# A change to a kernel

A Trainium2 kernel in raw Bass. Each change is traced through the code before it is run; then its result is given, and at the end why.

## The inputs

From the reference program:

~~~python
D_MODEL = 1024
BATCH = 1
SEQ = 256
DEPTH = 2
MEM_LEN = 256
XA_HEADS = 4
XA_HEAD_DIM = D_MODEL // XA_HEADS
D_FF = 256 * ((8 * D_MODEL // 3 + 255) // 256)
BRANCH_W = D_MODEL // 2
S5_GROUP = 16
S5_GROUPS = BRANCH_W // S5_GROUP
S5_STATE = 64
LRU_HEADS = 8
LRU_HEAD_DIM = BRANCH_W // LRU_HEADS
LRU_CONV = 4
LRU_C = 8.0
RW_HEAD_DIM = 64
RW_HEADS = BRANCH_W // RW_HEAD_DIM
RW_DECAY_RANK = 64
RW_A_RANK = 64
RW_GATE_RANK = 128
RW_COLS = 3 * BRANCH_W + RW_DECAY_RANK + RW_A_RANK + RW_GATE_RANK
N_BRANCH = 3
IN_COLS = BRANCH_W + 2 * BRANCH_W + RW_COLS + N_BRANCH * D_MODEL
IN_SPLITS = [BRANCH_W, 2 * BRANCH_W, 3 * BRANCH_W, 3 * BRANCH_W + RW_COLS]
RW_SPLITS = [BRANCH_W, 2 * BRANCH_W, 3 * BRANCH_W, 3 * BRANCH_W + RW_DECAY_RANK,
             3 * BRANCH_W + RW_DECAY_RANK + RW_A_RANK]
ALPHA = (2 * DEPTH) ** 0.25
BETA = (8 * DEPTH) ** -0.25
LN_EPS = 1e-5
RW_GN_EPS = 64e-5
kernel_name = "hybrid_s5_rglru_rwkv7_deepnorm_trunk"
~~~

The reference program's inputs, by name, type and shape:

~~~text
x: float32 [1, 256, 1024]
mem: float32 [1, 256, 1024]
ffn1_wg: float32 [2, 1024, 2816]
ffn1_wu: float32 [2, 1024, 2816]
ffn1_wd: float32 [2, 2816, 1024]
ln1_g: float32 [2, 1024]
ln1_b: float32 [2, 1024]
w_in: float32 [2, 1024, 6400]
s5_lam_re: float32 [2, 32, 64]
s5_lam_im: float32 [2, 32, 64]
s5_log_dt: float32 [2, 32]
s5_b_re: float32 [2, 32, 64, 16]
s5_b_im: float32 [2, 32, 64, 16]
s5_c_re: float32 [2, 32, 16, 64]
s5_c_im: float32 [2, 32, 16, 64]
s5_d: float32 [2, 512]
s5_glu_w1: float32 [2, 512, 1024]
s5_glu_w2: float32 [2, 512, 1024]
lru_conv_w: float32 [2, 4, 512]
lru_conv_b: float32 [2, 512]
lru_wa: float32 [2, 8, 64, 64]
lru_ba: float32 [2, 512]
lru_wx: float32 [2, 8, 64, 64]
lru_bx: float32 [2, 512]
lru_lambda: float32 [2, 512]
lru_w_out: float32 [2, 512, 1024]
rw_mu: float32 [2, 1792]
rw_w0: float32 [2, 512]
rw_w_up: float32 [2, 64, 512]
rw_a0: float32 [2, 512]
rw_a_up: float32 [2, 64, 512]
rw_g_up: float32 [2, 128, 512]
rw_k_k: float32 [2, 512]
rw_k_a: float32 [2, 512]
rw_r_k: float32 [2, 8, 64]
rw_ln_g: float32 [2, 512]
rw_ln_b: float32 [2, 512]
rw_w_out: float32 [2, 512, 1024]
mix_w_out: float32 [2, 1024, 1024]
ln2_g: float32 [2, 1024]
ln2_b: float32 [2, 1024]
xa_wq: float32 [2, 1024, 1024]
xa_wkv: float32 [2, 1024, 2048]
xa_wo: float32 [2, 1024, 1024]
ln3_g: float32 [2, 1024]
ln3_b: float32 [2, 1024]
ffn2_wg: float32 [2, 1024, 2816]
ffn2_wu: float32 [2, 1024, 2816]
ffn2_wd: float32 [2, 2816, 1024]
ln4_g: float32 [2, 1024]
ln4_b: float32 [2, 1024]
~~~

## The kernel

This version passes the check below. Parts that the changes do not touch are left out, as marked.

~~~python
from contextlib import ExitStack
import concourse.bass as bass
import numpy as np
from concourse import mybir
ALU = mybir.AluOpType
ACT = mybir.ActivationFunctionType
AX = mybir.AxisListType
F32 = mybir.dt.float32
F32R = mybir.dt.float32r
P = 128
D = 1024
T = 256
M = 256
L = 2
F = 2816
W = 512
NF = F // P
ND = D // P
NW = W // P
NT = T // P
# ... lines 21 to 29 left out
ALPHA = (2 * L) ** 0.25
# ... lines 31 to 33 left out
SPLIT = 3
PIECE = 1024
# ... lines 36 to 46 left out
ROWS_B = [(f"ln{n}_{x}", ND) for n in range(4) for x in "gb"]
CONST = [("ident", P), ("heads", P), ("maskG", P), ("strictT", C), ("off1T", C)] + \
# ... lines 49 to 51 left out
    at, where = start, {}
# ... lines 53 to 56 left out
CCOL, NCONST = columns(CONST)
PCOL_A, NA = columns(ROWS_A)
PCOL_B, NB = columns(ROWS_B, P)
def constants():
# ... lines 61 to 66 left out
    put("ident", p == j)
# ... lines 68 to 80 left out
    put("cols", np.array([np.pi / 2, 1e-12, GN_EPS, -0.5, LN_EPS / ALPHA ** 2, 1.0, 0.0, 0.0], np.float32)[None, :])
    return c
def ffn_items(i):
    out = []
    for j in range(NF // 2):
# ... lines 86 to 92 left out
    return out + [(f"d{i}", NF // 2 - 1)]
def plan():
# ... lines 95 to 98 left out
    mid += [("mix", j) for j in range(4)] + [("v", 2), ("v", 3)]
    zs = [zs[0], ("k0", 0)] + zs[1:6] + [("s5o", 0)] + zs[6:8] + [("s5o", 1)] + zs[8:10] + [("s5o", 2)] + zs[10:] + [("s5o", 3)]
    out = ffn_items(0) + [("bT", 0)] + zs + mid + [("q", j) for j in range(4)] + [("attn", h) for h in range(XH)]
    return out + [("wo", j) for j in range(4)] + ffn_items(1)
BANKS_OF = {"rowsT": 1, "memT": 4, "cT": 2, "bT": 4, "k0": 1, "s5o": 1, "g0": 2, "u0": 2, "g1": 2, "u1": 2, "z": 1, "gate": 1, "w1": 2, "w2": 2,
            "lru": 2, "rw": 2, "k": 1, "v": 1, "q": 1, "attn": 1}
NOT_WEIGHTS = ("attn", "rowsT", "cT", "bT", "k0", "s5o", "memT")
PLAN = plan()
WIDE = ("g0", "u0", "g1", "u1")
PIECES = [(kind, j, m) for kind, j in PLAN if kind not in NOT_WEIGHTS for m in range(2)]
# ... lines 109 to 120 stand in the diff
ROTA = [(x, b) for x in PLAN for b in range(BANKS_OF.get(x[0], 0))]
ROTA_AT = {x: n for n, x in enumerate(ROTA)}
ZORD = [x[1] for x in PLAN if x[0] == "z"]
def trunk(nc, io, consts, out):
    with ExitStack() as ctx:
# ... lines 126 to 136 left out
        def sem(name, n=None):
            s = nc.alloc_semaphore(name)
            per_layer[s.name] = n
            return s
        def at(s, n):
            return s, layer[0] * per_layer[s.name] + n
        raw, raw_at = sb("ring_raw", RAW * PIECE)
        ring_lo = nc.alloc_sbuf_tensor_at("ring_lo", [P, RAW * PIECE], F32R, offset=raw_at)
        ring_hi, _ = sb("ring_hi", SPLIT * PIECE, F32R)
        xtok_t, _ = sb("x_tok", NT * D)
        xT_t, _ = sb("xT", 2 * ND * T, F32R)
# ... lines 148 to 151 left out
        cst, _ = sb("constants", (NCONST + 7) // 8 * 8)
        pcol, _ = sb("param_columns", 2 * P)
        small, _ = sb("small", 512)
        wgate, _ = sb("lru_gate_weights", 2 * NW * P)
        ups, _ = sb("up_weights", 2 * W)
        bT, _ = sb("s5_b", 2 * NW * P)
        cT, _ = sb("s5_c", 2 * NW * P)
# ... lines 159 to 175 left out
        ident = const("ident")
# ... lines 177 to 180 left out
        xT = [view(xT_t, i * ND * T, ND, T) for i in range(2)]
# ... lines 182 to 241 left out
        xf = view(work, 6144, ND, T)
# ... lines 243 to 275 left out
        banks = [ctx.enter_context(nc.psum_tensor(f"bank{b}", [P, 512], F32)) for b in range(4)]
        upper = ctx.enter_context(nc.psum_tensor("banks4to7", [P, 2048], F32))
# ... lines 278 to 284 left out
        def rota(kind, j, b=0):
            return ROTA_AT[((kind, j), b)] % 4
# ... lines 287 to 297 left out
        s_piece = sem("piece_multiplied", len(PIECES))
        s_hi = sem("weights_hi")
# ... lines 300 to 306 stand in the diff
        s_oh = sem("o_hi", 4)
        s_par = sem("parameters_loaded", 16 * N_PAR_DMA)
# ... lines 309 to 313 left out
        s_sum = sem("ffn_halves_added", 4 * NF)
        s_silu = sem("silu_done", NF)
        s_h = sem("hidden_done", NF)
# ... lines 317 to 321 left out
        s_xha = sem("xT_hi_from_act", 8)
        s_xhd = sem("xT_hi_from_dve", 8)
        s_lnx = sem("ln_normalised_dve", 4)
        s_zuh = sem("zu_rounded", 1)
# ... lines 326 to 333 stand in the diff
        s_p2 = sem("prep_act", 6)
        s_p3 = sem("prep_pool", 6)
# ... lines 336 to 431 left out
        def released(item, b):
            kind, j = item
            if kind in WIDE:
                return s_sum, sum_count(kind, j, b)
            if kind == "rowsT":
                return s_pcol, 1
            if kind == "cT":
                return s_bce, b + 1
            if kind == "bT":
                return s_bce, 2 + b + 1
            if kind == "k0":
                return s_bce, 7
            if kind == "s5o":
                return s_y5d, j + 1
            if kind == "memT":
                return s_memTl, b + 1
            if kind == "z":
                return s_z, ZORD.index(j) + 1
            if kind == "gate":
                return s_gact, j + 1
            if kind == "w2":
                return s_glu, 2 * j + b + 1
            if kind == "w1":
                return s_m, 2 * j + b + 1
            if kind == "lru":
                return s_m, 4 + 2 * j + b + 1
            if kind == "rw":
                return s_m, 8 + 2 * j + b + 1
            if kind == "k":
                return s_kv, j + 1
            if kind == "v":
                return s_kv, 4 + j + 1
            if kind == "q":
                return s_q, j + 1
            if kind == "attn":
                return s_oe, j + 1
            raise KeyError(kind)
# ... lines 469 to 486 left out
        def number(kind, j, m, l=None):
# ... lines 488 to 496 left out
        def split_index(kind, j, m=1, ahead=0, l=None, further=True):
# ... lines 498 to 509 left out
            def mark(self, ins, s):
                ins.then_inc(s, 1)
                self.n[s.name] = self.n.get(s.name, 0) + 1
                return self.n[s.name]
            def then(self, ins, s=None):
                s = s or self.chain
                self.eng.wait_ge(s, self.mark(ins, s))
# ... lines 517 to 558 left out
        def _(sp):
# ... lines 560 to 562 left out
            def piece(l, n):
# ... lines 564 to 569 left out
            for l in range(L):
                if l == 0:
                    for n in range(RAW):
                        piece(0, n)
                    sp.wait_ge(s_zero, 1)
                    matrices = parameter_matrices(0)
                    for n in range(RAW, len(PIECES)):
                        piece(0, n)
# ... lines 578 to 581 left out
                else:
                    params = parameter_rows(l) + parameter_matrices(l)
                    for n in range(len(PIECES)):
                        piece(l, n)
                        for dst, src, s in params[4 * n:4 * n + 4]:
                            sp.dma_start(dst, src).then_inc(s, 16)
            for i, (t, c0, n) in enumerate(LAST_PARTS):
# ... lines 589 to 592 left out
        def _(pe):
            mm = nc.tensor.matmul
            def claim(kind, j, b=0):
                r = ROTA_AT[((kind, j), b)]
                if r >= 4:
                    pe.wait_ge(*at(*released(*ROTA[r - 4])))
                elif layer[0]:
                    s, v = released(*max((x for x in ROTA if ROTA_AT[x] % 4 == r), key=ROTA_AT.get))
                    pe.wait_ge(*at(s, v - per_layer[s.name]))
                return banks[r % 4]
            def take(kind, j, m):
# ... lines 604 to 606 left out
                _, nk, cols = source(0, kind, j, m)
                return [slot(ring_hi, SPLIT_AT[n] % SPLIT, nk, cols), slot(ring_lo, n % RAW, nk, cols)]
            def mm3(o, a, b, first, last, **kw):
                mm(o, a[0], b[0], start=first, stop=False, **kw)
                mm(o, a[0], b[1], start=False, stop=False, **kw)
                return mm(o, a[1], b[0], start=False, stop=last, **kw)
            def half_chunk(kind, j, m, src, ready=None):
                if (kind, j) in PLAIN:
                    n = number(kind, j, m)
                    loaded(pe, n)
                    w, o = slot(raw, n % RAW, NW, 256), claim(kind, j, m)
# ... lines 618 to 621 left out
                elif kind in SQUARE:
                    o, w = claim(kind, j, m), take(kind, j, m)
# ... lines 624 to 627 left out
                elif kind in WIDE:
                    n, o = number(kind, j, m), claim(kind, j, m)
# ... lines 630 to 638 left out
                else:
                    if m == 0:
                        claim(kind, j)
                    o = banks[rota(kind, j)]
                    w = take(kind, j, m)
                    for i, k in enumerate(range(ND) if kind == "k" else (4, 5, 0, 1, 6, 7, 2, 3)):
                        if ready is not None and i % 2 == 0:
# ... lines 646 to 649 left out
            def first_chunk(kind, j, n):
                order, wide = (4, 5, 6, 7, 0, 1, 2, 3), kind in WIDE
                ws, os = [], []
                for m in range(2):
                    if wide or m == 0:
                        o = claim(kind, j, m)
                    os.append((o[:, 0:T], o[:, T:2 * T]) if wide else (o[:, m * T:(m + 1) * T],) * 2)
                    ws.append(take(kind, j, m))
                    for i, k in enumerate(order):
                        if m == 0 and i % 2 == 0:
                            if k < 4:
                                pe.wait_ge(*at(s_xha, 2 * n + k // 2 + 1))
                            else:
                                pe.wait_ge(*at(s_xhd, 2 * n + k // 2 - 1))
                        for w in ws[m]:
                            mm(os[m][0], w[:, k, :], xT[0][:, k, :], start=((wide or m == 0) and i == 0 and w is ws[m][0]),
                               stop=(wide and i == ND - 1 and w is ws[m][1]), skip_group_check=True)
# ... lines 667 to 676 stand in the diff
            def program_start(kind, j):
                order = (4, 5, 6, 7, 0, 1, 2, 3)
                pieces = [number(kind, j, m) for m in range(2)]
                his = [slot(ring_hi, SPLIT_AT[n] % SPLIT, ND, P) for n in pieces]
                os = [claim(kind, j, m) for m in range(2)]
                for m in range(2):
                    pe.wait_ge(s_hi, SPLIT_AT[pieces[m]] + 1)
                    for i, k in enumerate(order):
                        if m == 0 and i % 2 == 0:
                            pe.wait_ge(s_preA if k < 4 else s_preD, k // 2 % 2 + 1)
                        mm(os[m][:, 0:T], his[m][:, k, :], xT[0][:, k, :], start=(i == 0), stop=False,
                           skip_group_check=True)
                for m in range(2):
                    for i, k in enumerate(order):
                        if m == 0 and i % 2 == 0:
                            pe.wait_ge(s_preX, i // 2 + 1)
                        mm(os[m][:, T:2 * T], his[m][:, k, :], xT[1][:, k, :], start=False, stop=(i == ND - 1),
                           skip_group_check=True)
                for m in range(2):
                    lo = take(kind, j, m)[1]
                    for i, k in enumerate(order):
                        last = mm(os[m][:, 0:T], lo[:, k, :], xT[0][:, k, :], start=False, stop=(i == ND - 1),
# ... lines 699 to 703 left out
            def token_piece(kind, j, m, src, first):
                w = take(kind, j, m)
                for t in range(NT):
                    for h in range(2):
                        last = mm3(banks[4 + 2 * t + h][:, :], [x[:, held(kind, j) + m, t * P:(t + 1) * P] for x in src],
                                   [x[:, 0, 512 * h:512 * (h + 1)] for x in w], first and m == 0, False)
                last.then_inc(s_piece, 1)
            def by_token(kind, j, src, first, last_chunk):
                if last_chunk:
                    return token_last(kind, j, src)
                for m in range(2):
                    token_piece(kind, j, m, src, first)
            def token_last(kind, j, src):
                ws = [take(kind, j, m) for m in range(2)]
                for t in range(NT):
                    for h in range(2):
                        for m, w in enumerate(ws):
# ... lines 721 to 726 left out
            def ffn(i):
                for kind, j in ffn_items(i):
                    if kind[0] in "gu":
                        if kind == "g0" and j == 0 and layer[0] == 0:
# ... lines 731 to 733 left out
                        else:
                            by_channel(kind, j, xT)
                    elif kind == "cT":
                        turn_bc("cT", (0, 1))
                    elif kind == "rowsT":
                        o = claim("rowsT", 0)
# ... lines 740 to 742 left out
                        nc.tensor.transpose(o[:, 0:NA], prow[0:NA, 0, :], ident[0:NA, 0:NA])
                        nc.tensor.transpose(o[:, P:P + NB - P], prow[0:NB - P, 1, :], ident[0:NB - P, 0:NB - P])\
                            .then_inc(s_rowsT, 1)
                    else:
                        if j == 0 and (i or layer[0]):
# ... lines 748 to 757 stand in the diff
                    last = turn(0, d)
# ... lines 759 to 770 stand in the diff
                    pe.wait_ge(*at(s_p3, b + 1 + (2 if kind == "bT" else 0)))
                    for t in range(NW):
                        last = nc.tensor.transpose(o[:, t * P:(t + 1) * P], src[:, t, :], ident)
                    last.then_inc(s_bcT, 1)
            def s5_k0():
                o = claim("k0", 0)
                for t in range(NW):
                    for i in range(2):
                        for q in range(4):
                            c = slice(32 * q, 32 * q + 32)
# ... lines 781 to 784 left out
            for t in range(NT):
                pe.wait_ge(s_prex[t], 16)
                for b in (2, 3, 0, 1):
                    for d in (2 * b, 2 * b + 1):
                        last = nc.tensor.transpose(banks[4 + b][:, (d % 2) * T + t * P:(d % 2) * T + (t + 1) * P],
                                                   xtok[:, t, d * P:(d + 1) * P], ident)
                    if t == 1:
                        last.then_inc(s_preT, 1)
            for i in range(15):
                mm(banks[1][:, 0:P], ident, ident, start=True, stop=True)
            for l in range(L):
# ... lines 796 to 798 left out
                ln_turn(0, lambda: turn_bc("bT", (2, 3)))
                zq = list(ZORD)
                def z_chunk():
                    if len(zq) == len(ZORD):
                        first_chunk("z", zq.pop(0), 0)
                    else:
                        by_channel("z", zq.pop(0), xT)
                def s5_in(t):
# ... lines 807 to 812 left out
                    for i in range(2):
                        for j, w in enumerate((bT1, bT)):
                            for q in range(4):
                                r = slice(32 * q, 32 * q + 32)
# ... lines 817 to 820 left out
                def s5_out(t):
# ... lines 822 to 825 left out
                    o = claim("s5o", t)[:, 0:T].rearrange("p (j k) -> p j k", j=2)
                    def term(j, at_k, n, w, c, i, stop=False):
                        for q in range(4):
                            r = slice(32 * q, 32 * q + 32)
# ... lines 830 to 832 left out
                    for q in range(4):
                        r = slice(32 * q, 32 * q + 32)
# ... lines 835 to 847 left out
                for step in (("in", 1), None, ("out", 0), ("in", 2), None, ("out", 1), ("in", 3), None, ("out", 2), None):
                    if step is None or step == ("in", 1):
                        z_chunk()
                        z_chunk()
                    if step is None:
# ... lines 853 to 1030 left out
                for c in range(NC):
# ... lines 1032 to 1071 left out
                    if c >= 1:
                        for h in range(8):
                            t, par = h // 2, h % 2
                            r = slice(C * par, C * par + C)
# ... lines 1076 to 1079 left out
                os = [claim("memT", 0, b) for b in range(4)]
                for b in range(4):
                    for d in (2 * b, 2 * b + 1):
                        for t in range(2):
                            last = nc.tensor.transpose(os[b][:, (d % 2) * M + t * P:(d % 2) * M + (t + 1) * P],
                                                       memtok[:, t, d * P:(d + 1) * P], ident)
# ... lines 1086 to 1090 left out
                def memory_values(j):
                    o = claim("v", j)
# ... lines 1093 to 1114 left out
                for j in range(4):
                    pe.wait_ge(*at(s_ml, j + 1))
                    by_token("mix", j, merged_r, j == 0, j == 3)
                memory_values(2)
                ln_turn(1)
                memory_values(3)
                def scores(h):
# ... lines 1122 to 1124 left out
                    o = claim("attn", h)
# ... lines 1126 to 1130 left out
                def turn_p(h):
                    pe.wait_ge(*at(s_pn, h + 1))
                    for t in range(NT):
                        for m in range(2):
                            last = nc.tensor.transpose(banks[rota("attn", h)][:, m * T + t * P:m * T + (t + 1) * P],
                                                       attn_p[:, h, t, m * P:(m + 1) * P], ident)
# ... lines 1137 to 1145 left out
                by_channel("q", 1, xT)
                scores(0)
                by_channel("q", 2, xT)
                scores(1)
                by_channel("q", 3, xT)
# ... lines 1151 to 1155 left out
                def project(j, m):
                    pe.wait_ge(*at(s_oe, j + 1))
                    token_piece("wo", j, m, oT, j == 0)
# ... lines 1159 to 1166 left out
                project(1, 1)
                project(2, 0)
# ... lines 1169 to 1178 stand in the diff
            def f(o, i, func, **kw):
                return nc.scalar.activation(o, i, func, **kw)
            hi_at = [0]
            def hi_to(kind, j, m=1, ahead=0, l=None, further=True):
                while hi_at[0] <= split_index(kind, j, m, ahead, l, further):
                    i = hi_at[0]
                    if i >= SPLIT:
                        act.wait_ge(s_piece, SPLITS[i - SPLIT] + 1)
                    loaded(act, SPLITS[i])
                    st.mark(f(hi_flat(i), raw_flat(SPLITS[i]), ACT.Copy), s_hi)
                    hi_at[0] += 1
            def normalise(n, t):
                if t == 1:
                    act.wait_ge(*at(s_lnc, n + 1))
                    act.wait_ge(*at(s_lnr, NT * n + 2))
                    x = xtok[:, 1, 0:512]
                    st.mark(f(x, x, ACT.Copy, scale=rstd[1]), s_lnxa)
# ... lines 1196 to 1211 stand in the diff
                act.wait_ge(*at(s_sum, sum_count(f"g{i}", j, 1)))
                st.mark(f(sil[j % 2], sil[j % 2], ACT.Silu), s_silu)
            def hidden_hi(i, j):
                hi_to(f"u{i}", j, 1, ahead=2)
                act.wait_ge(*at(s_h, i * (NF // 2) + j + 1))
# ... lines 1217 to 1220 left out
            def rotation(q, *piece):
                act.wait_ge(*at(s_rot, 4 * q + 1))
                sl = slice(8 * q, 8 * q + 8)
                st.mark(f(sinT[:, sl, :], rot[0], ACT.Sin, scale=float(np.pi)), s_rots)
                hi_to(*piece)
                act.wait_ge(*at(s_rot, 4 * q + 2))
                st.mark(f(cosT[:, sl, :], rot[1], ACT.Sin, scale=-float(np.pi), bias=HALF_PI), s_rots)
            for dst, src, s in parameter_rows(0):
                act.dma_start(dst, src).then_inc(s, 16)
            for b in range(2):
                act.wait_ge(s_preT, 3 + b)
                f(xT[0][:, 2 * b:2 * b + 2, :], bank(4 + b, 2, T), ACT.Copy).then_inc(s_preA, 1)
            for l in range(L):
# ... lines 1234 to 1258 left out
                steps = {2: [prep1], 4: [prep2, prep3], 5: [lambda: rotation(0, "u0", 5, 0)],
                         8: [lambda: rotation(1, "u0", 8, 0)], 9: [lambda: prep_evac("cT", (0, 1))]}
                for j in range(NF // 2):
                    if j in steps:
                        hi_to("g0", j)
                    for g in steps.get(j, ()):
# ... lines 1265 to 1267 left out
                def ln_weights(n):
# ... lines 1269 to 1278 left out
                    for k, x in enumerate("gb"):
                        act.dma_start(lnbc[:, k, :], io[f"ln{n + 1}_{x}"][l].unsqueeze(0).to_broadcast([P, D]))\
                            .then_inc(s_lnw, 16)
                ln_weights(0)
                hi_to("z", ZORD[0], 0, further=False)
                normalise(0, 0)
# ... lines 1285 to 1291 stand in the diff
                dst.update({6 + k: zrw[:, 2 * k:2 * k + 2, 1:] for k in range(7)})
                act.wait_ge(*at(s_bce, 6))
                act.wait_ge(*at(s_rot, 8))
                for j in ZORD:
# ... lines 1296 to 1299 left out
                    if j == ZORD[10]:
# ... lines 1301 to 1303 left out
                    if j == ZORD[0]:
# ... lines 1305 to 1345 left out
                def glu_sigmoid(j, between):
                    for b in range(2):
                        if b:
                            hi_to(*between, further=False)
# ... lines 1350 to 1449 left out
                hi_to("mix", 0)
# ... lines 1451 to 1459 left out
                ln(1)
# ... lines 1461 to 1489 left out
                hi_to("wo", 0, 0)
                q_evac(3)
                hi_to("wo", 0)
# ... lines 1493 to 1497 left out
                hi_to("wo", 1, 0)
                p_evac(2)
                o_hi(1)
                hi_to("wo", 1)
                p_evac(3)
                o_hi(2)
                hi_to("wo", 2, 0)
                o_hi(3)
                ln_weights(2)
                hi_to("g1", 0, 0, further=False)
# ... lines 1508 to 1514 stand in the diff
                ln_weights(3)
                hi_to("d1", NF // 2 - 1, further=False)
                if l + 1 < L:
                    hi_to("g0", 0, 0, l=l + 1, further=False)
# ... lines 1519 to 1525 stand in the diff
        def _(dve):
            st = Steps(dve, c_dve)
# ... lines 1528 to 1530 left out
            def lo_to(kind, j, m=1, ahead=0, l=None, further=True):
                while lo_at[0] <= split_index(kind, j, m, ahead, l, further):
                    i = lo_at[0]
                    if LO_AT[SPLITS[i]][0] == "dve":
                        dve.wait_ge(s_hi, i + 1)
                        n = SPLITS[i]
                        st.mark(tt(lo_flat(n), raw_flat(n), hi_flat(i), ALU.subtract), s_lo["dve"])
                    lo_at[0] += 1
            def ln(n, kind, j, scale, after, within=(), between=(), halfway=()):
                if n in (1, 2):
                    dve.wait_ge(*at(s_xg, 4 * n - 2))
                for t in range(NT):
                    for h in range(2):
                        if t == 0 or h == 0:
                            dve.wait_ge(*at(s_acc, 3 * n + 2 * t + h + 1))
                        else:
                            done_chunk(dve, kind, j)
                        x = xtok[:, t, 512 * h:512 * h + 512]
                        ins = stt(x, banks[4 + 2 * t + h][:, :], scale, x, ALU.mult, ALU.add)
                        if h == 1:
                            st.then(ins, s_lny)
                        else:
                            st.then(ins)
                        st.then(v.bn_stats(stats[t][:, 6 * h:6 * h + 6], x))
                    st.then(v.bn_aggr(mv[t], stats[t]))
                    st.mark(ts(vare[t], mv[t][:, 1:2], LNE, None, ALU.add), s_lnv)
                    if t == 0:
                        for piece in halfway:
                            lo_to(*piece, further=False)
                if n == 3 and layer[0] == L - 1:
                    return
                x = xtok[:, 1, 0:512]
                st.mark(ts(x, x, mv[1][:, 0:1], None, ALU.subtract), s_lnc)
                for piece in within:
                    lo_to(*piece, further=False)
                dve.wait_ge(*at(s_lnr, NT * n + NT))
                x = xtok[:, 1, 512:D]
                st.mark(ts(x, x, mv[1][:, 0:1], rstd[1], ALU.subtract, ALU.mult), s_lnx)
                def affine(o, b):
                    for d in (2 * b, 2 * b + 1):
                        ins = ts(o[:, d, :], bank(4 + b, 2, T)[:, d % 2, :], pc(f"ln{n}_g", d), pc(f"ln{n}_b", d),
                                 ALU.mult, ALU.add)
                    return ins
                for piece in between:
                    lo_to(*piece, further=False)
# ... lines 1576 to 1587 stand in the diff
                ins = v.tensor_reduce(o[:, m * T:(m + 1) * T], x.rearrange("p (a t) -> p t a", a=2), AX.X, ALU.add)
                if kind[0] == "g" or m == 0:
                    return st.mark(ins, s_sum)
                st.then(ins, s_sum)
            def gate_sums(i, j):
                if layer[0] or i * (NF // 2) + j >= 2:
                    dve.wait_ge(*at(s_h, i * (NF // 2) + j - 1))
                add_halves(f"g{i}", j, 0, sil[j % 2])
                add_halves(f"g{i}", j, 1, sil[j % 2])
            def up_sum(i, j, m):
                if m == 0 and (layer[0] or i * (NF // 2) + j >= 2):
                    dve.wait_ge(*at(s_hl, i * (NF // 2) + j - 1))
                add_halves(f"u{i}", j, m, htmp[j % 2])
            def product(i, j):
                dve.wait_ge(*at(s_silu, i * (NF // 2) + j + 1))
# ... lines 1603 to 1626 left out
            for b in (2, 3):
                dve.wait_ge(s_preT, b - 1)
                v.tensor_copy(xT[0][:, 2 * b:2 * b + 2, :], bank(4 + b, 2, T)).then_inc(s_preD, 1)
            for b in (2, 3, 0, 1):
# ... lines 1631 to 1634 left out
                sl = slice(2 * b, 2 * b + 2)
                tt(xT[1][:, sl, :], bank(4 + b, 2, T), xT[0][:, sl, :], ALU.subtract).then_inc(s_preX, 1)
# ... lines 1637 to 1643 left out
            def angle_reduced():
# ... lines 1645 to 1649 left out
                st.then(ts(rnd, rnd, MAGIC, None, ALU.subtract))
# ... lines 1651 to 1662 left out
            def softplus_series(first, end):
                for k in range(first, end, -2):
# ... lines 1665 to 1697 left out
            def factor_imaginary():
# ... lines 1699 to 1701 left out
                st.then(tt(t1, t1, t2, ALU.subtract))
                st.then(tt(fi, t1, den, ALU.mult))
            def factor_next():
                st.then(tt(t1, fr, lbr, ALU.mult))
                st.then(tt(t2, fi, nim, ALU.mult))
                st.then(tt(fr1, t1, t2, ALU.subtract))
# ... lines 1708 to 1710 left out
            def turns_product(q):
                sl = slice(8 * q, 8 * q + 8)
                time = const("time")[:, 0:H].unsqueeze(1).to_broadcast([P, 8, H])
                st.then(tt(rot[0], time, phi[:, sl].unsqueeze(2).to_broadcast([P, 8, H]), ALU.mult))
            def turns_fraction():
                st.then(tt(rot[0], rot[0], rot[1], ALU.subtract), s_rot)
            def turns_size():
                st.then(stt(rot[1], rot[0], -1.0, rot[0], ALU.mult, ALU.max), s_rot)
            def rotation_square(q):
                sl = slice(8 * q, 8 * q + 8)
                dve.wait_ge(*at(s_rots, 2 * q + 2))
                st.then(stt(rot[2], sinT[:, sl, :], -2.0, sinT[:, sl, :], ALU.mult, ALU.mult))
            def rotation_sine(q):
                sl = slice(8 * q, 8 * q + 8)
                st.then(stt(sinT[:, sl, :], sinT[:, sl, :], 2.0, cosT[:, sl, :], ALU.mult, ALU.mult), s_rot)
            def rotation_cosine(q):
                st.then(ts(cosT[:, 8 * q:8 * q + 8, :], rot[2], 1.0, None, ALU.add), s_rot)
            def ffn1_step(j):
                lo_to("g0", j, 0, further=False)
# ... lines 1730 to 1741 left out
                lo_to("g0", j, 1, further=False)
# ... lines 1743 to 1752 left out
                lo_to("u0", j, 0, further=False)
                if j in (4, 7):
                    st.then(ts(rot[1], rot[1], MAGIC, None, ALU.subtract))
# ... lines 1756 to 1761 left out
                lo_to("u0", j, 1, further=False)
# ... lines 1763 to 1771 left out
                lo_to("u0", j, 1, 1, further=False)
# ... lines 1773 to 1779 left out
                lo_to("u0", j, 1, 2, further=False)
# ... lines 1781 to 1788 left out
            for l in range(L):
                layer[0] = l
# ... lines 1791 to 1797 stand in the diff
                    src = upper[:, :].rearrange("p (h b c) -> p h b c", h=2, b=2)[:, :, b, 0:T]\
                        .rearrange("p h (i k) -> p h i k", i=2)
# ... lines 1800 to 1805 left out
                    st.then(tt(s5w[:, :, 1, :], s5m[:, 0, :, 1, :], s5m[:, 1, :, 0, :], ALU.subtract))
# ... lines 1807 to 1812 left out
                    lo_to(*piece)
# ... lines 1814 to 1823 left out
                lo_to("z", ZORD[1], further=False)
# ... lines 1825 to 1828 left out
                lo_to("z", ZORD[1])
                dve.wait_ge(*at(s_xg, 2))
                for t in range(NW):
                    for b in range(2):
                        lo_to("z", ZORD[2 + 2 * t + b], 0)
                        s5_half(t, b, ("z", ZORD[2 + 2 * t + b]))
                def shift(a, n):
                    before = shifted[:, 0:n, :]
                    st.then(tt(before, zrw[:, a:a + n, 0:T], zrw[:, a:a + n, 1:T + 1], ALU.subtract))
# ... lines 1838 to 1851 left out
                lo_to("z", ZORD[10], 0)
                shift(12, 2)
                s5_skip(2)
                lo_to("z", ZORD[10])
                shift(4, 2)
                lo_to("z", ZORD[11], 0)
                shift(6, 2)
                lo_to("z", ZORD[11])
# ... lines 1860 to 1862 left out
                lo_to("z", ZORD[12], 0)
                shift(0, 4)
                lo_to("z", ZORD[12])
# ... lines 1866 to 1876 left out
                st.then(tt(sw, dec, sw, ALU.subtract), s_dec)
# ... lines 1878 to 1920 left out
                def merge(k):
                    j, b = (k % 4) // 2, k % 2
                    sl = slice(2 * (k % 4), 2 * (k % 4) + 2)
# ... lines 1924 to 2002 left out
                for i in range(5):
# ... lines 2004 to 2024 left out
                    if i == 2:
                        dve.wait_ge(*at(s_ylh, 1))
                        st.mark(tt(ly_r[1], ly, ly_r[0], ALU.subtract), s_yll)
                    lo_to(*fill[i + 1], 0, further=False)
                for c in range(NC):
                    dve.wait_ge(*at(s_U, c + 1))
                    for par in range(2):
                        r = slice(C * par, C * par + C)
# ... lines 2033 to 2048 left out
                def mem_lo(b):
                    dve.wait_ge(*at(s_memTe, b + 1))
                    sl = slice(2 * b, 2 * b + 2)
                    st.mark(tt(memT[1][:, sl, :], bank(rota("memT", 0, b), 2, M), memT[0][:, sl, :], ALU.subtract),
# ... lines 2053 to 2074 left out
                def merged_lo(j):
                    dve.wait_ge(*at(s_mh, j + 1))
                    sl = slice(2 * j, 2 * j + 2)
                    st.mark(tt(merged_r[1][:, sl, :], merged[:, sl, :], merged_r[0][:, sl, :], ALU.subtract), s_ml)
                lo_to("v", 0, further=False)
                dve.wait_ge(*at(s_yrwh, 1))
                st.mark(tt(yrw_r[1], wk[0], yrw_r[0], ALU.subtract), s_yrwl)
# ... lines 2082 to 2090 left out
                lo_to("mix", 0, 0)
                merged_lo(2)
# ... lines 2093 to 2099 stand in the diff
                    k = slice(NT * h, NT * h + NT)
                    st.then(v.tensor_reduce(nmax[:, k], bank(rota("attn", h), NT, M), AX.X, ALU.max))
                    st.then(ts(nmax[:, k], nmax[:, k], -1.0 / 16.0, None, ALU.mult), s_mx)
                def normalise(h):
                    dve.wait_ge(*at(s_ex2, h + 1))
                    k = slice(NT * h, NT * h + NT)
# ... lines 2106 to 2110 left out
                def o_evac(h):
                    dve.wait_ge(*at(s_o, h + 1))
                    dve.wait_ge(*at(s_oh, h + 1))
                    sl = slice(2 * h, 2 * h + 2)
                    st.mark(tt(oT[1][:, sl, :], bank(rota("attn", h), 2, T), oT[0][:, sl, :], ALU.subtract), s_oe)
# ... lines 2116 to 2122 left out
                lo_to("wo", 0, 0)
                score_max(2)
                lo_to("wo", 0)
# ... lines 2126 to 2129 left out
                lo_to("wo", 1, 0)
                o_evac(1)
                lo_to("wo", 1)
                o_evac(2)
# ... lines 2134 to 2144 stand in the diff
            tt(xtok[:, 0, :], xtok[:, 0, :], lnbc[:, 1, :], ALU.add).then_inc(s_last, 1)
            st.then(stt(xtok[:, 1, :], xtok[:, 1, :], mv[1][:, 0:1], lnbc[:, 0, :], ALU.subtract, ALU.mult))
# ... lines 2147 to 2151 left out
        def _(pool):
# ... lines 2153 to 2155 left out
            g.memset(reg_r[:, 7296:8192], 0.0)
            g.memset(wgate[:, :], 0.0).then_inc(s_zero, 1)
# ... lines 2158 to 2164 stand in the diff
                    if t == 0:
# ... lines 2166 to 2184 stand in the diff
                st.then(tt(lo_flat(n), raw_flat(n), hi_flat(i), ALU.subtract), s_lo["pool"])
            def hidden_lo(i, j):
                pool.wait_ge(*at(s_hh, i * (NF // 2) + j + 1))
                at_j = held("d", j)
                hi, lo = (x[:, at_j:at_j + 2, :].rearrange("p a t -> p (a t)") for x in hT)
                st.mark(tt(lo, htmp[j % 2], hi, ALU.subtract), s_hl)
            piece_lo("g0", 0, 0, 0)
            for l in range(L):
# ... lines 2193 to 2211 left out
                for i in range(4):
# ... lines 2213 to 2215 left out
                    st.then(tt(bt_tmp[0], bt_tmp[0], bt_tmp[1], ALU.add if i % 2 else ALU.subtract))
# ... lines 2217 to 2229 left out
                st.then(g.tensor_scalar(o_neg, o_re, -1.0, None, ALU.mult), s_c1)
                tt(c_tmp[0], ci, lr, ALU.mult)
# ... lines 2232 to 2238 stand in the diff
                st.then(g.memset(lx[:, :, 0:3], 0.0), s_zz)
# ... lines 2240 to 2249 stand in the diff
        'lru_wa', 'lru_ba', 'lru_wx', 'lru_bx', 'lru_lambda', 'lru_w_out', 'rw_mu', 'rw_w0', 'rw_w_up', 'rw_a0',
        'rw_a_up', 'rw_g_up', 'rw_k_k', 'rw_k_a', 'rw_r_k', 'rw_ln_g', 'rw_ln_b', 'rw_w_out', 'mix_w_out', 'ln2_g',
# ... lines 2252 to 2268 left out
~~~

## The check

Each version is built for the chip and then run in the instruction-level simulator with its race detector on. The run must end, and the outputs must be finite and agree with the reference within bounds. A version can fail by a data race, a semaphore race, a deadlock, NaN or inf, wrong values, a read of memory that it has not written, or a refusal by the build. The simulator fills memory that was never written with NaN and refuses most reads of bytes that still belong to an earlier tile.

## Change 1, to the kernel above

~~~diff
--- before.py
+++ after.py
@@ -109,12 +109,12 @@
 INDEX = {x: n for n, x in enumerate(PIECES)}
 PLAIN = (("w1", 0),)
 SQUARE = ("w1", "w2", "lru", "rw")
-POOL_LO = [("g0", 0, 0), ("g1", 0, 0), ("z", 0, 0)]
+POOL_LO = [(_kind, 0, _m) for _kind in ("g0", "g1", "z") for _m in range(2)]
 SPLIT_AT = {}
 LO_AT = {}
 for _n, _x in enumerate(PIECES * L):
     if _x[:2] not in PLAIN:
-        _who = "pool" if _x in POOL_LO else "dve"
+        _who = "pool" if _x in POOL_LO and _n != 1 else "dve"
         SPLIT_AT[_n] = len(SPLIT_AT)
         LO_AT[_n] = (_who, sum(w == _who for w, _ in LO_AT.values()))
 SPLITS = list(SPLIT_AT)
@@ -300,7 +300,6 @@
         s_lo = {"dve": sem("weights_lo_dve"), "pool": sem("weights_lo_pool")}
         s_hh = sem("hidden_hi", NF)
         s_hl = sem("hidden_lo", NF)
-        s_xTp = sem("xT_lo_from_pool", 8)
         s_mh = sem("merged_hi", 4)
         s_ml = sem("merged_lo", 4)
         s_memTl = sem("memory_lo", 4)
@@ -326,8 +325,8 @@
         s_zul = sem("zu_low", 1)
         s_lnxa = sem("ln_normalised_act", 8)
         s_lnT = sem("ln_turned", 20)
-        s_xTa = sem("xT_from_act", 8)
-        s_xTd = sem("xT_from_dve", 8)
+        s_xTa = sem("xT_from_act", 12)
+        s_xTd = sem("xT_lo", 16)
         s_xg = sem("x_tok_scaled_by_pool", 6)
         s_xgd = sem("x_tok_scaled_by_dve", 10)
         s_p1 = sem("prep_dve", 4)
@@ -667,10 +666,7 @@
                 for m in range(2):
                     for i, k in enumerate(order):
                         if m == 0 and i % 2 == 0:
-                            if k < 4:
-                                pe.wait_ge(*at(s_xTp, 2 * n + k // 2 + 1))
-                            else:
-                                pe.wait_ge(*at(s_xTd, 2 * n + k // 2 - 1))
+                            pe.wait_ge(*at(s_xTd, 4 * n + i // 2 + 1))
                         last = mm(os[m][1], ws[m][0][:, k, :], xT[1][:, k, :], start=False,
                                   stop=(i == ND - 1), skip_group_check=True)
                     last.then_inc(s_piece, 1)
@@ -748,10 +744,19 @@
                             pe.wait_ge(*at(s_lny, 3 * NT * i))
                         pe.wait_ge(*at(s_hl, i * (NF // 2) + j + 1))
                         by_token(kind, j, hT, j == 0, j == NF // 2 - 1)
-            def ln_turn(n, between=None):
+            def keep_clocked(o, count):
+                for _ in range(count):
+                    nc.tensor.transpose(o[:, 0:P], ident, ident)
+            def last_bank():
+                item = max((x for x in ROTA if ROTA_AT[x] % 4 == 0), key=ROTA_AT.get)
+                pe.wait_ge(*at(*released(*item)))
+                return banks[0]
+            def ln_turn(n, between=None, idle=None):
                 def turn(t, d):
                     return nc.tensor.transpose(banks[4 + d // 2][:, (d % 2) * T + t * P:(d % 2) * T + (t + 1) * P],
                                                xtok[:, t, d * P:(d + 1) * P], ident)
+                if idle is not None:
+                    keep_clocked(idle, 11)
                 pe.wait_ge(*at(s_lny, NT * n + NT))
                 pe.wait_ge(*at(s_lnxa, NT * n + 1))
                 for d in range(ND):
@@ -759,12 +764,16 @@
                 last.then_inc(s_lnT, 1)
                 if between:
                     between()
+                if idle is not None:
+                    keep_clocked(idle, 8)
                 pe.wait_ge(*at(s_lnx, n + 1))
                 for b in (2, 3, 0, 1):
                     if b == 0:
                         pe.wait_ge(*at(s_lnxa, NT * n + 2))
                     turn(1, 2 * b)
                     turn(1, 2 * b + 1).then_inc(s_lnT, 1)
+                if idle is not None:
+                    keep_clocked(idle, 4)
             def turn_bc(kind, bs):
                 for b in bs:
                     o, src = claim(kind, 0, b), (c_bd if kind == "cT" else b_bd)[b]
@@ -1169,10 +1178,10 @@
                 project(2, 1)
                 pe.wait_ge(*at(s_oe, 4))
                 token_last("wo", 3, oT)
-                ln_turn(2)
+                ln_turn(2, idle=claim("g1", 0, 0))
                 ffn(1)
                 if l + 1 < L:
-                    ln_turn(3)
+                    ln_turn(3, idle=last_bank())
         @block.scalar
         def _(act):
             st = Steps(act, c_act)
@@ -1196,16 +1205,19 @@
                     return
                 act.wait_ge(*at(s_lnb, n + 1))
                 st.mark(f(xtok[:, 0, :], xtok[:, 0, :], ACT.Identity, scale=rstd[0], bias=nbias[0]), s_lnxa)
-            def ln(n):
+            def ln(n, third=None):
                 def affine(o, b):
                     for d in (2 * b, 2 * b + 1):
                         ins = f(o[:, d, :], bank(4 + b, 2, T)[:, d % 2, :], ACT.Identity, scale=pc(f"ln{n}_g", d),
                                 bias=pc(f"ln{n}_b", d))
                     return ins
+                if third:
+                    hi_to(*third, further=False)
                 for b in range(2):
                     act.wait_ge(*at(s_lnT, 5 * n + 4 + b))
                     st.mark(affine(xT[0], b), s_xha)
-                for b in range(2):
+                act.wait_ge(*at(s_xhd, 2 * n + 2))
+                for b in (3, 0, 1):
                     st.mark(affine(xf, b), s_xTa)
             def silu(i, j):
                 hi_to(f"u{i}", j, 1, ahead=1, further=False)
@@ -1285,7 +1297,7 @@
                 prep_evac("bT", (0, 1))
                 hi_to("z", ZORD[0], further=False)
                 normalise(0, 1)
-                ln(0)
+                ln(0, ("z", ZORD[1], 0))
                 prep_evac("bT", (2, 3))
                 dst = {0: zu[:, 0:2, :], 1: zu[:, 2:4, :], 2: lx[:, 0:2, 3:], 3: lx[:, 2:4, 3:],
                        4: ly[:, 0:2, :], 5: ly[:, 2:4, :]}
@@ -1508,7 +1520,7 @@
                 normalise(2, 0)
                 hi_to("g1", 0, 1, further=False)
                 normalise(2, 1)
-                ln(2)
+                ln(2, ("u1", 0, 0))
                 for j in range(NF // 2):
                     silu(1, j)
                     hidden_hi(1, j)
@@ -1519,7 +1531,7 @@
                     normalise(3, 0)
                     hi_to("g0", 0, 1, l=l + 1, further=False)
                     normalise(3, 1)
-                    ln(3)
+                    ln(3, ("u0", 0, 0, 0, l + 1))
                 else:
                     normalise(3, 0)
         @block.vector
@@ -1576,12 +1588,18 @@
                 for b in range(2, 4):
                     dve.wait_ge(*at(s_lnT, 5 * n + b))
                     st.mark(affine(xT[0], b), s_xhd)
-                for piece in after:
-                    lo_to(*piece, further=False)
-                for b in range(2, 4):
+                if n == 1:
+                    lo_to(*after, further=False)
+                st.then(affine(xf, 2))
+                for i, b in enumerate((2, 3, 0, 1)):
                     sl = slice(2 * b, 2 * b + 2)
-                    st.then(affine(xf, b))
+                    if b != 2:
+                        dve.wait_ge(*at(s_xTa, 3 * n + i))
+                    if b < 2:
+                        dve.wait_ge(*at(s_xha, 2 * n + b + 1))
                     st.mark(tt(xT[1][:, sl, :], xf[:, sl, :], xT[0][:, sl, :], ALU.subtract), s_xTd)
+                if after and n != 1:
+                    lo_to(*after, further=False)
             def add_halves(kind, j, m, o):
                 dve.wait_ge(*at(s_piece, INDEX[(kind, j, m)] + 1))
                 x = banks[rota(kind, j, m)]
@@ -1791,7 +1809,7 @@
                 for j in range(NF // 2):
                     ffn1_step(j)
                 lo_to("d0", NF // 2 - 1, further=False)
-                ln(0, "d0", NF // 2 - 1, 0.5 / ALPHA, [("z", ZORD[0])])
+                ln(0, "d0", NF // 2 - 1, 0.5 / ALPHA, ("z", ZORD[1], 0))
                 def s5_half(t, b, piece):
                     sl = slice(4 * t + b, 4 * t + b + 3, 2)
                     cs, sn = (x[:, sl, :].unsqueeze(2).to_broadcast([P, 2, 2, H]) for x in (cosT, sinT))
@@ -2093,7 +2111,7 @@
                 lo_to("mix", 0)
                 merged_lo(3)
                 lo_to("v", 2, 0, further=False)
-                ln(1, "mix", 3, 1.0 / ALPHA, [("q", 0, 0)], [("v", 3, 0)], [("v", 3)], [("v", 2)])
+                ln(1, "mix", 3, 1.0 / ALPHA, ("q", 0, 0), [("v", 3, 0)], [("v", 3)], [("v", 2)])
                 lo_to("q", 0)
                 def score_max(h):
                     dve.wait_ge(*at(s_sc, h + 1))
@@ -2134,11 +2152,11 @@
                 lo_to("wo", 2, 0)
                 o_evac(3)
                 lo_to("wo", 3, further=False)
-                ln(2, "wo", 3, 1.0 / ALPHA, [("g1", 0)])
+                ln(2, "wo", 3, 1.0 / ALPHA, ("u1", 0, 0))
                 for j in range(NF // 2):
                     hidden(1, j)
                 lo_to("d1", NF // 2 - 1, further=False)
-                ln(3, "d1", NF // 2 - 1, 0.5 / ALPHA, [("g0", 0, 1, 0, l + 1)] if l + 1 < L else [])
+                ln(3, "d1", NF // 2 - 1, 0.5 / ALPHA, ("u0", 0, 0, 0, l + 1) if l + 1 < L else None)
             dve.wait_ge(*at(s_lnw, 32 * 4))
             dve.wait_ge(*at(s_lnxa, NT * 3 + 1))
             st.then(tt(xtok[:, 0, :], xtok[:, 0, :], lnbc[:, 0, :], ALU.mult))
@@ -2158,7 +2176,7 @@
             def ln(n, first=None):
                 final = n == 3 and layer[0] == L - 1
                 if first:
-                    piece_lo(*first)
+                    piece_lo(*first, 0)
                 for t in range(NT):
                     pool.wait_ge(*at(s_lnv, NT * n + t + 1))
                     st.then(tt(rstd[t], vare[t], NEG_HALF, ALU.pow), s_lnr)
@@ -2166,19 +2184,17 @@
                         st.mark(g.tensor_scalar(nbias[0], mv[0][:, 0:1], rstd[0], -1.0, ALU.mult, ALU.mult), s_lnb)
                 if final:
                     return
-                for b in range(2):
-                    pool.wait_ge(*at(s_xTa, 2 * n + b + 1))
-                    sl = slice(2 * b, 2 * b + 2)
-                    st.mark(tt(xT[1][:, sl, :], xf[:, sl, :], xT[0][:, sl, :], ALU.subtract), s_xTp)
+                if first:
+                    piece_lo(*first, 1)
                 if n >= 2:
                     return
                 pool.wait_ge(*at(s_lnw, 32 * (n + 1)))
-                pool.wait_ge(*at(s_xTd, 2 * n + 2))
+                pool.wait_ge(*at(s_xTd, 4 * n + 4))
                 pool.wait_ge(*at(s_lnT, 5 * n + 5))
                 for t in range(NT if n else 1):
                     st.then(tt(xtok[:, t, :], xtok[:, t, :], lnbc[:, 0, :], ALU.mult), s_xg)
                     st.then(tt(xtok[:, t, :], xtok[:, t, :], lnbc[:, 1, :], ALU.add), s_xg)
-            def piece_lo(kind, j, m, l=None):
+            def piece_lo(kind, j, l, m):
                 n = number(kind, j, m, l)
                 i = SPLIT_AT[n]
                 pool.wait_ge(s_hi, i + 1)
@@ -2232,7 +2248,7 @@
                 st.then(tt(c_tmp[1], cr, li, ALU.mult))
                 st.then(tt(o_im, c_tmp[0], c_tmp[1], ALU.subtract), s_c1)
                 hidden_lo(0, 10)
-                ln(0, ("z", ZORD[0], 0))
+                ln(0, ("z", ZORD[0], l))
                 pool.wait_ge(*at(s_bce, 6))
                 pool.wait_ge(*at(s_rot, 8))
                 st.then(g.memset(zrw[:, :, 0:1], 0.0), s_zz)
@@ -2240,10 +2256,10 @@
                 pool.wait_ge(*at(s_nrm, 1))
                 st.then(tt(kkn, kkn, NEG_HALF.to_broadcast([P, 2 * NT * NW]), ALU.pow), s_nrr)
                 ln(1)
-                ln(2, ("g1", 0, 0))
+                ln(2, ("g1", 0, l))
                 for j in range(NF // 2):
                     hidden_lo(1, j)
-                ln(3, ("g0", 0, 0, l + 1) if l + 1 < L else None)
+                ln(3, ("g0", 0, l + 1) if l + 1 < L else None)
 N_PAR_DMA = len(ROWS_A) + len(ROWS_B)
 _INS = ['x', 'mem', 'ffn1_wg', 'ffn1_wu', 'ffn1_wd', 'ln1_g', 'ln1_b', 'w_in', 's5_lam_re', 's5_lam_im', 's5_log_dt',
         's5_b_re', 's5_b_im', 's5_c_re', 's5_c_im', 's5_d', 's5_glu_w1', 's5_glu_w2', 'lru_conv_w', 'lru_conv_b',
~~~

### Trace

1. Hunks in order.
   - POOL_LO: the second half-pieces of g0/g1/z chunk 0 go to Pool, except global piece 1.
   - Semaphores: `s_xTp` removed; `s_xTa` has 12 per layer, `s_xTd` 16.
   - PE `first_chunk`: low-part waits become `4 * n + i // 2 + 1`.
   - PE `ln_turn`: `keep_clocked` transposes into an idle PSUM bank; `last_bank`; calls for n = 2 and 3.
   - ACT `ln`: an optional third `hi_to`, a wait on `s_xhd`, `xf` blocks 3, 0, 1.
   - DVE `ln`: `xf` block 2, all four subtractions into `xT[1]`, `after` as one tuple, moved later except for n = 1.
   - DVE, ACT and Pool callers; Pool `piece_lo` argument order, with its xT subtraction removed.

2. Counts of the hand-off. ACT marks `s_xTa` three times per ln, DVE marks `s_xTd` four times. Four lns give 12 and 16, the new constants. The last layer's ln(3) returns early, but no layer follows it. In DVE's loop, b = 2 (i = 0) needs no ACT wait, b = 3 waits `3n+1`, b = 0 waits `3n+2`, b = 1 waits `3n+3`. ACT's order (3, 0, 1) matches these. Each semaphore has one incrementing engine in the printed lines, so no other increment can meet a wait.

3. PE side: order (4,5,6,7,0,1,2,3). i = 0 waits `4n+1` and reads k = 4, 5, which is block 2; i = 2 waits `4n+2`, block 3; i = 4, block 0; i = 6 waits `4n+4`, block 1. This is the DVE mark order. For layer 1's g0 the call line is left out; an index of -1 gives 16 - 4 + 1 = 13, the first mark of layer 0's ln(3), and the neighbouring `s_xha` formula scales the same way (8 - 2 + 1 = 7).

4. Data written before it is subtracted. `tt(xT[1]..., xf..., xT[0]...)`: block 2 has `st.then(affine(xf, 2))`, which waits for an instruction issued on the strict-FIFO VectorE queue after both xT[0] writes, so xT[0] blocks 2 and 3 are complete too. Block 3's xf comes from ACT under `s_xTa`. Blocks 0 and 1 have the `s_xTa` wait and also `s_xha, 2n+b+1`. Closed.

5. PSUM collision? The Trainium skill's PSUM page says even two reads by ScalarE and VectorE of one bank and quadrant collide. ACT now reads bank 7 for block 3, which DVE also reads for xT[0]. `act.wait_ge(*at(s_xhd, 2 * n + 2))` holds ACT until DVE's last bank-7 read is done. Afterwards DVE reads only bank 6, while ACT reads banks 7, 4, 5. PE's ordered turns: ACT's first affines wait `s_lnT` 5n+4 and 5n+5, DVE's 5n+2 and 5n+3. The next PE writes to banks 4 to 7 follow `first_chunk`, whose last wait `4n+4` implies DVE saw `3n+3`, hence every ACT read. Closed.

6. Reuse of xf. Block 3 is a region ACT newly writes. ACT waits for `s_xhd`, and DVE's earlier accesses lie in front of that mark; waits that protected the old DVE write are behind it too, except the weight wait in `after`, which concerns ring pieces. The reader of all four blocks is now DVE, finished at `4n+4`. ACT's z evacuations depend on PE pieces that waited for it, and Pool waits `s_xTd, 4 * n + 4` before scaling `xtok`. For n ≥ 2 Pool returns without it, but `hidden_lo` waits `s_hh`, reached through ACT, DVE's hidden product and PE pieces. Writing xT[1] blocks 0 and 1 from DVE: old PE reads precede the turn transposes in PE order, and DVE waited for `s_lnT`.

7. Does ACT waiting on DVE while DVE waits on ACT make a cycle? DVE marks `s_xhd` before any `s_xTa` wait. ACT's xha marks precede its `s_xhd` wait. For n = 1, DVE's `lo_to("q", 0, 0)` stands after both `s_xhd` marks, so even if ACT rounds q only after its ln, ACT gets through. For other n, `after` stands after the subtractions. No cycle.

8. The third high piece against a ring of SPLIT = 3. For n = 0 the plan has `zs[0], ("k0", 0)` then `zs[1:6]`, k0 is not a weight, so z ZORD[1] m = 0 is two pieces after z0 m = 0. Its slot predecessor is d0's final m = 1 piece, since `ffn_items` ends with d. That product ends before PE enters `ln_turn(0)`, and ACT is already past `normalise(0, 1)`. For n = 2 the predecessor is wo 3 m = 1; for n = 3, d1's last m = 1. That u follows g directly lies partly in left-out lines 86 to 92; the step order g j, u j, then u j ahead agrees with it. The wait `s_piece, SPLITS[i - SPLIT] + 1` can be met before ln's outputs are needed. The tuple ("u0", 0, 0, 0, l + 1) fits (kind, j, m, ahead, l) in both `hi_to` and `lo_to`.

9. Pool pieces. `piece_lo(kind, j, l, m)`: the opening call ("g0",0,0,0) gives l = 0, m = 0; `piece_lo(*first, 0)` and `(*first, 1)` with ("z", ZORD[0], l) give m = 0 and 1. Pool order: g0 0; z 0, z 1; g1 0, 1; layer-1 g0 0, 1; then z, g1. `LO_AT` counts in the same piece order, seven pieces before layer 1's z. Global piece 1, g0 0 m = 1 of layer 0 if g0 leads, stays with DVE, which `lo_to` does through its own test; `_n != 1` does not strike layer 1. Nobody duplicates a piece, since `lo_to` skips Pool's.

10. Pool waiting on `s_hi` between LN parts: m = 0 before `s_lnv`, as before; m = 1 after both `s_lnr` marks and `s_lnb`. ACT does the m = 1 rounding before `normalise(·, 1)`, needing only `s_lnb` before it. No hold-up of rstd. Closed.

11. Idle transposes, n = 2. `claim("g1", 0, 0)` waits for ROTA[r-4]; wo has no rota bank, and the four last entries are attn 0 to 3, so it waits `s_oe` 1, already waited by PE in `project`. DVE's `o_evac` waits `s_oh` too, so both readers have finished. The transposes write columns 0:128 of that bank. Can leftovers leak into g1? `first_chunk` sets `start` on the first matmul for wide kinds, which, by the PSUM page, clears the bits of the whole bank; the columns T:2T then overwrite on clear bits. PE's MATMULs complete in program order, so the overwrite is ordered. Claiming twice repeats a met wait.

12. n = 3. `last_bank` waits for the last bank-0 rota user of the current layer; `released(*item)` unpacks ((kind, j), b) properly, as `claim` does. That user is a g1/u1 half, and its DVE sum precedes the hidden values PE already consumed for d1, so it is met. It uses `at` with the current layer, before layer changes. The later layer-1 `claim` for r = 0 computes the same value through `v - per_layer`. The next user on that bank comes later in PE order. Operands `ident, ident` into a 128-column fp32 bank slice are legal forms already printed for transposes.

13. Remaining neighbours. ACT's block-3 affine reads parameter columns 6 and 7; a rewrite in layer 1 follows PE's rowsT transposes, behind `first_chunk` waits covering the ACT reads. The last layer passes `None` for DVE's `after`, and DVE returns before using it. Left-out lines could hold an old `s_xTd` count; nothing printed shows one.

14. No printed line yields a fault. The riskiest access is ACT's read of bank 7 for xf block 3, closed by the wait `s_xhd, 2 * n + 2`; the next is the idle bank, closed by `claim` and `last_bank`. The forecast is a pass, with leftover doubt in unseen counts.

Verdict before the run: it passes the check (chance of passing: 86 in 100).

### Result

The version passed the check. It also gave the right result on a Trainium2 chip.

## Why change 1 passed

A near version failed with a data race:

~~~text
PsumBankConflict: PSUM bank conflict (core 0): Activation READ(banks4to7) and the earlier DVE READ(banks4to7) both use PSUM bank 7, partitions 0-31, and nothing orders them: the earlier instruction is DVE instruction #218 and engine Activation is only synchronized with DVE instructions through #214.
[cut]
~~~

From that version to this one:

~~~diff
--- before.py
+++ after.py
@@ -1217,4 +1217,5 @@
                     act.wait_ge(*at(s_lnT, 5 * n + 4 + b))
                     st.mark(affine(xT[0], b), s_xha)
+                act.wait_ge(*at(s_xhd, 2 * n + 2))
                 for b in (3, 0, 1):
                     st.mark(affine(xf, b), s_xTa)
~~~

The most fragile spot is bank 7. The change moves `affine(xf, b)` for block 3 from DVE to ACT, while DVE still reads that bank for `affine(xT[0], b)` with b = 3. Before the added line, ACT's `affine` calls waited only on the `s_lnT` values `5n+4` and `5n+5`. Those are PE increments, and PE's turns of blocks 0 and 1 do not depend on DVE having read block 3.

The line `act.wait_ge(*at(s_xhd, 2 * n + 2))` supplies the missing order. DVE marks `s_xhd` twice per norm, the second time on its last block-3 read of bank 7. After that DVE reads only bank 6, while ACT reads banks 7, 4 and 5.

The near version lacks exactly this line. Its message reports an Activation READ and an earlier DVE READ of bank 7, with ACT synchronized with DVE only through #214 while the read is #218. The message names no source lines; in the printed code, the pair on bank 7 that the added line orders is ACT's xf block 3 and DVE's xT[0] block 3.

The deciding rule is in the Trainium skill's PSUM page and in the message: two engines on one bank and quadrant must be ordered, reads against reads included. The near version on a chip: not run.

The trace in hindsight. The forecast was right, and step 5 decided it: it named the bank-7 read pair and the `s_xhd` wait that the near version lacks. One statement is too narrow: step 10 says that ACT's m = 1 rounding needs only `s_lnb` before it, but for n = 0 the line `prep_evac("bT", (0, 1))` also stands in front of it, and `hi_to` has its own waits on the load and on `s_piece`. The conclusion of step 10 on rstd holds, because Pool marks both `s_lnr` values before its m = 1 piece. Recounted: 12 and 16 marks in a layer with all four lns (the last layer's ln(3) adds none), first low-part wait 13 in layer 1, seven Pool pieces before layer 1's z, and d0's last m = 1 piece three split pieces before ZORD[1] m = 0. Step 3 assumed the call index -1, step 8 rested partly on the left-out order in `ffn_items`, and step 13 left open an old `s_xTd` count in unseen lines. The simulator pass settles those doubts for the checker, and the chip gave the right result too.

To carry over. When a PSUM read moves to another engine, check that the new reader waits for the old engine's remaining reads of that bank; a wait on the matmul engine that filled it does not order two readers.
